# A change to a kernel

A Trainium2 kernel in raw Bass. Each change is traced through the code before it is run; then its result is given, and at the end why.

## The inputs

From the reference program:

~~~python
D_MODEL = 2048
BATCH = 1
SEQ = 256
DEPTH = 1
CHUNK = 64
Q_BLOCK = 128
N_MIXERS = 3
RMS_EPS = 1e-6
SB_HEADS = 16
SB_HEAD_DIM = D_MODEL // SB_HEADS
HG_HEADS = 16
HG_KEY_DIM = D_MODEL // HG_HEADS
HG_VAL_DIM = D_MODEL // HG_HEADS
HG_WIDTH = HG_HEADS * HG_KEY_DIM
MLA_HEADS = 16
MLA_NOPE = 128
MLA_ROPE = 64
MLA_V = 128
MLA_Q_RANK = 768
MLA_KV_RANK = 512
ROPE_THETA = 10000.0
D_FF = 4 * D_MODEL
LEFT_CHUNKS = 8
BAND = LEFT_CHUNKS + 1
MIX_WIDTH = D_MODEL
ATTN_WIDTH = MIX_WIDTH // 2
POOL_WIDTH = MIX_WIDTH - ATTN_WIDTH
HEAD_DIM = 128
N_HEADS = ATTN_WIDTH // HEAD_DIM
REL_CLIP = 128
POOL_WINDOWS = (2, 4, 8, 16)
N_POOL_GROUPS = len(POOL_WINDOWS)
POOL_GROUP = POOL_WIDTH // N_POOL_GROUPS
IN_WIDTH = 3 * ATTN_WIDTH + POOL_WIDTH
D_FF_2 = 5632
CONV_WIDTH = 3
NORM_EPS = 1e-6
_drawn_inputs = setup_inputs
def setup_inputs(seed=0):
    out = dict(first_inputs(seed))
    for name, value in second_inputs(seed + 1).items():
        if name != "x":
            out[name + "_2"] = value
    return out
def setup_inputs(seed=0):
    import zlib
    import numpy as np
    out = dict(_drawn_inputs(seed))
    spreads = {}
    factors = {'norm_mix': 3.372,
     'norm_mlp': 2.848,
     'pre_mix_g_2': 3.315,
     'rel_bias_2': 4.647,
     'pool_scale_2': 3.78,
     'post_mix_g_2': 3.456,
     'pre_ffn_g_2': 3.311,
     'conv_b_2': 6.974,
     'post_ffn_g_2': 4.804}
    for name, (base, spread) in spreads.items():
        noise = np.random.default_rng([zlib.crc32(name.encode()), seed]).standard_normal(out[name].shape)
        drawn = base * np.exp(spread * noise) if base else spread * noise
        out[name] = __import__('jax').numpy.asarray(drawn.astype(out[name].dtype))
    for name, factor in factors.items():
        out[name] = (out[name] * factor).astype(out[name].dtype)
    return out
~~~

## The kernel

This version passes the check below. Parts that the changes do not touch are left out, as marked.

~~~python
import concourse.bass as bass
from concourse import mybir
from contextlib import ExitStack
F32 = mybir.dt.float32
F32R = mybir.dt.float32r
ALU = mybir.AluOpType
ACT = mybir.ActivationFunctionType
MAX_X = mybir.AxisListType.X
KT = 16
TOK = 256
STRIP = 512
NRAW = 6
NW = 5
# ... lines 14 to 22 left out
class Plan:
    def __init__(self, sem):
        self.sem, self.sems, self.count = sem, {}, {}
        self.steps, self.later_steps, self.at = [], {}, 0
        self.pieces = []
    def done(self, name, by=1):
        if name not in self.sems:
            self.sems[name], self.count[name] = self.sem(f"s_{name}"), 0
        self.count[name] += by
        return self.sems[name], self.count[name]
    def step(self, kind, **kw):
        self.steps.append(dict(kind=kind, **kw))
        return self.steps[-1]
    def after(self, i, job, ahead=False):
        jobs = self.later_steps.setdefault(i, [])
        jobs.insert(0 if ahead else len(jobs), job)
    def later(self, n, job):
        i, left = self.at, 4 * n
        while left > 0:
            i += 1
            left -= QUARTERS.get(self.pieces[i]["kind"], 4) if i < len(self.pieces) else 4
        self.after(i, job)
# ... lines 45 to 51 stand in the diff
    def side_set():
        assert not taken
        return 2
    ident0, tri0, ones0 = done("const_set"), done("const_set"), done("const_set")
    ident, tri = done("const_cut"), done("const_cut")
    step("consts", set=(ident0, tri0, ones0), cut=(ident, tri))
# ... lines 58 to 72 left out
    def strip(w, col, ks, mov, tiles, evac, koff=0):
        first = len(p.pieces)
        strips[0] += 1
        for n, kp in enumerate(ks):
            src = (w, "rows", kp * 256, col)
# ... lines 78 to 80 left out
    def strip_pair(w, s4, ks, tail, mov, tiles, evacs, koff=0, sevens=(), fold=None, lead=None):
        plain = [kp for kp in ks if kp not in sevens]
        first, n = len(p.pieces), len(plain) - tail
# ... lines 84 to 101 left out
    def seven(w, s4, kp, mov, tiles, pair, koff, m, opens, fold):
        for i, kind in enumerate(("s0", "s1", "s2", "s3")):
            src = (w, "rows", kp * 256, (s4 + i) * STRIP) if i < 2 else None
            p.pieces.append(dict(src=src, shape=2, mov=mov, kt=2 * (kp - koff), tiles=tiles, kind=kind, m=m, first=False,
                                 opens=opens, last=False, evac=None, early=None, strip=None, pair=pair,
                                 fold=fold if i == 3 else None, closes=fold is not None))
    def squares(n, buf, need, odd="T1"):
        name = odd if n % 2 else "E"
        sq, half = done("sq_squared"), done("sq_halved")
        quart = done("sq_quartered") if n else None
        total = done("sq_total")
        step("squares", n=n, src=buf, buf=name, need=need, free=list(free[name]), zs_free=list(free["zs"]),
             sq=sq, half=half, quart=quart, total=total, before=st.get("total") if n else None)
        free[name] = [total]
        st["total"] = total
    def rms(name, col):
        s = side_set()
        total, mean, root = done("rms_total"), done("rms_mean"), done("rms_root")
        rec, sq, prod = done("rms_rec"), done("rms_rec"), done("rms_rec")
        r, scaled = done("rms_r"), done("rms_r")
        step("rms", set=s, col=col, need=st["total"], free=list(free[f"set{s}"]), ones=ones0,
             total=total, mean=mean, root=root, rec=rec, sq=sq, prod=prod, r=r, scaled=scaled)
        free["zs"], free[f"set{s}"] = [total], [mean]
        st[name + "c"] = scaled
    mixed_tokens = {}
# ... lines 127 to 133 stand in the diff
            mixed_tokens[mov, j] = lo
        return d[3]
    def fold_into(to, s4, fresh=False):
# ... lines 137 to 143 stand in the diff
                st["fold", s4], st["fold", s4 + 1] = marks[-1], marks[-1]
                taken.clear()
            later(1, second)
        return f
    def row_squares(n, need, gained=False):
        sq = [done("row_squared") for t in range(2)]
        step("row_squares", n=n, need=need, gained=gained, t0_free=list(free["T0"]), done=sq)
        free["T0"], st["rows_sq"] = [sq[1]], sq[1]
        return sq
    def row_norm(into):
        total, mean, root = done("row_total"), done("rms_mean"), done("rms_root")
        rec, sq, prod, r = done("rms_rec"), done("rms_rec"), done("rms_rec"), done("rms_r")
        step("row_norm", need=st["rows_sq"], total=total, mean=mean, root=root, rec=rec, sq=sq, prod=prod, r=r)
        st[into] = r
    def row_pair():
        total, mean = done("row_total", 2), done("rms_mean", 2)
        first = dict(root=done("rms_root"), rec=done("rms_rec"), sq=done("rms_rec"), prod=done("rms_rec"), r=done("rms_r"))
# ... lines 161 to 169 left out
        hi = [done("tile_hi") for j in range(4)]
# ... lines 171 to 175 left out
    def move_rows(n, gain_name, need, behind=4):
# ... lines 177 to 193 left out
    def trip(s, k, n, how, col, need, landed_to, behind=4):
# ... lines 195 to 209 left out
        def landed():
            first, *others = st["landing"]
            st["landing"] = []
            first()
            for job in others:
                job()
# ... lines 216 to 220 left out
    def common(s, k, need=()):
        copied, summed = done("low_copied"), done("low_added")
# ... lines 223 to 225 left out
    def evac_qk(which, g, col, rname):
        n = next_trip()
        def f(s, k):
            def landed(moved):
                turned = done("qk_turned")
                step("turn_strip", to="qk", g=g, which=which, need=[moved, *free[f"qk{g % 2}"], *(free["QK1"] if g == 1 else [])],
                     done=turned)
                free["T0"] = [turned]
                st["k" if which else "q", g] = turned
# ... lines 235 to 254 left out
    def sb_scores(g):
        def f():
# ... lines 257 to 263 left out
            def halves():
# ... lines 265 to 289 left out
    first = {}
    for g in range(4):
        for which, name in enumerate("qk"):
# ... lines 293 to 299 left out
    for g in range(4):
        at = first["v", g] + (7 if g else 12)
# ... lines 302 to 304 left out
    def evac_rows(s4, gain_name=None, more=None):
        def f(s, k):
            added = [done("rows_added") for t in range(2)]
# ... lines 308 to 336 left out
    for s4 in (0, 2):
        strip_pair("sb_w_o", s4, ALL8, 0 if s4 else 2, "oHL1", oHL_tiles, [evac_rows(s4, "mlp"), evac_rows(s4 + 1, "mlp")])
    hid_tiles = [None] * 24
    def evac_relu(t0, mixed):
        n = next_trip()
        def f(s, k):
            def landed(moved):
                turned = done("hid_turned")
                step("turn_strip", to="T1", need=[moved, *free["T1"]], done=turned)
                free["T0"], free["T1"] = [turned], [turned]
                later(1, lambda: high(turned))
# ... lines 348 to 359 left out
    def load_bias(s, k):
        loaded, cut = done("bias", 16), done("bias_cut")
# ... lines 362 to 369 left out
    at = 0
# ... lines 371 to 375 left out
        for s4 in (0, 2):
# ... lines 377 to 390 left out
    def evac_pool(u):
        n = next_trip()
        def f(s, k):
            def landed(moved):
                turned = done("win_turned")
                step("turn_strip", to="E", need=[moved, *free["E"]], done=turned)
                free["T0"] = [turned]
                rounds = []
                for i in range(2 * u + 2):
                    rounds.append((done("win_added"), done("win_copied")))
                step("windows", u=u, turned=turned, w_free=list(free["qk1"]), rounds=rounds)
                last = list(rounds[-1])
                free["E"], free["qk1"] = last, last
                later(5 if u == 0 else 8, lambda: means(last))
# ... lines 405 to 426 left out
    def pool_piece(j):
        p.pieces.append(dict(src=("pool_w_2", "groups", 2 * j, 0), shape=4, mov="oHL2", kt=4 * j, tiles=pool_tiles,
                             kind="P", first=True, last=True, evac=evac_mix(j), early=None, strip=None))
# ... lines 430 to 479 left out
    def evac_mixed(s4):
        def f(s, k):
# ... lines 482 to 500 left out
            added = {}
# ... lines 502 to 533 left out
    for s4 in (0, 2):
# ... lines 535 to 539 left out
    def evac_conv(j, which, t0, last):
        n = next_trip()
        def f(s, k):
            name = "E" if which else "zs"
            def landed(moved):
                u = done("conv_turned")
                step("turn_strip", to="T1", need=[moved, *free["T1"]], done=u)
                free["T0"] = [u]
                free["T1"] = [u]
                later(1, lambda: newest(u))
# ... lines 550 to 562 left out
            def gated(c):
# ... lines 564 to 570 left out
                def halves():
# ... lines 572 to 590 left out
    def evac_y(c, s4):
        def f(s, k):
# ... lines 593 to 597 left out
            for t in range(2):
# ... lines 599 to 610 left out
                total, part = done("row_total"), done("row_total")
# ... lines 612 to 619 left out
                step("y_last", total=total, part=part, mean=mean, root=root, rec=rec, prod=prod, r=r, parts=parts,
                     squared=st["yq", t], staged=(lo_sem, len(p.pieces)), **side, **kw)
        return f
    def gain_rows():
        st["g_row"] = done("gain_rows", 16)
        step("row_of_gains", name="last", need=[(mm_sem, p.at + 1)], done=st["g_row"])
    at = 0
    for c, n in enumerate((6, 5)):
# ... lines 628 to 632 left out
        for s4 in (0, 2):
            i = strip_pair("w_down_2", s4, tuple(range(2 * at, 2 * (at + n))), 0 if s4 else 2, "hid2", hid_tiles,
                           [evac_y(c, s4), evac_y(c, s4 + 1)], koff=2 * at,
                           sevens=(2 * at, 2 * at + 1, 2 * at + 4) if c == 0 or s4 == 0 else (),
                           fold=fold_into("xn", s4, fresh=c == 0), lead=4 if s4 else 2 * n - 5)
# ... lines 638 to 640 left out
        at += n
    N = len(p.pieces)
    raw = [done(f"raw{i}", 0)[0] for i in range(NRAW)]
    hi_sem, lo_sem, mm_sem, row0_sem = (done(n, 0)[0] for n in ("w_hi", "w_lo", "mm", "mm_row0"))
    p.raw, p.hi, p.lo, p.mm, p.row0, p.N = raw, hi_sem, lo_sem, mm_sem, row0_sem, N
    loaded = [i for i in range(N) if p.pieces[i]["src"]]
    raw_of = {i: r for r, i in enumerate(loaded)}
    def load(r):
        if r < len(loaded):
            step("load", i=loaded[r], slot=r % NRAW, need=(lo_sem, loaded[r - NRAW] + 1) if r >= NRAW else None, done=raw[r % NRAW])
    def landed(i):
        return raw[raw_of[i] % NRAW], 16 * (raw_of[i] // NRAW + 1)
# ... lines 653 to 664 stand in the diff
    def split(i):
        if i < 8:
            first_tiles(2 * i, 2 * i + 2)
        if i < 3:
            step("split_half", i=i, t=0, loaded=half[i][0], hi=half[i][1], lo=half[i][2])
            step("split_half", i=i, t=1, loaded=(raw[i], 16), hi=(hi_sem, i + 1), lo=(lo_sem, i + 1))
            load_x_rest(i)
            load(raw_of[i] + NRAW)
        elif i < N and p.pieces[i]["kind"][0] == "s":
            sums_and_split(i)
        elif i < N:
            step("split", i=i, part="N", slot=raw_of[i] % NRAW, loaded=landed(i), used=(mm_sem, i - NW + 1) if i >= NW else None,
                 hi=(hi_sem, i + 1), lo=(lo_sem, i + 1))
            load_x_rest(i)
            load(raw_of[i] + NRAW)
# ... lines 680 to 707 left out
    for i in range(N):
        q = p.pieces[i]
        p.at = i
# ... lines 711 to 713 left out
        need = []
# ... lines 715 to 737 left out
        if i < N - HELD:
            step("products", i=i, need=need, lo=(lo_sem, i + 1), rows=(0, 1), row0=q["kind"] == "N" and q["last"],
# ... lines 740 to 744 left out
        else:
            step("products", i=i, need=need, lo=(lo_sem, i + 1), rows=(0,), row0=q["last"], half=None)
# ... lines 747 to 759 left out
        p.at = i
# ... lines 761 to 764 left out
def build(nc, A, out):
    with ExitStack() as ctx:
        def sb(name, shape, dt=F32):
            return ctx.enter_context(nc.sbuf_tensor(name, shape, dt))
        xN = sb("xN", [128, 2, 2048])
        QK = sb("QK", [128, 4096])
# ... lines 771 to 773 left out
        T0 = sb("T0", [128, 4, TOK])
        T1 = sb("T1", [128, 4, TOK])
        zs = sb("zs", [128, 1536])
# ... lines 777 to 788 left out
        def area(*specs):
            with ExitStack() as phase:
                return [phase.enter_context(nc.sbuf_tensor(n, sh, dt)) for n, sh, dt in specs]
        E_lo, = area(("E_lo", [128, 1536], F32R))
        E = sb("E", [128, 1536])
# ... lines 794 to 797 left out
        g_row, = area(("g_row", [128, 2048], F32))
        sb("front", [128, 8192])
        A1, vb1, oHL1 = attention_area(1)
        xT, = area(("xT", [128, KT, TOK], F32))
        E_hi, = area(("E_hi", [128, 2, 1536], F32R))
        hid1, hidMix1 = area(("hid1", [128, 24, 2 * TOK], F32R), ("hidMix1", [128, 3, 4, TOK], F32R))
        A2, vb2, oHL2 = attention_area(2)
# ... lines 805 to 811 stand in the diff
        mT = QK[:, :].rearrange("p (t q) -> p t q", t=KT)
        W0, W1 = mT[:, 8:12, :], mT[:, 12:16, :]
        Bt = vb2[:, :].rearrange("p (h k) -> p h k", h=8)
        vbv = {n: v[:, :].rearrange("p (j t n) -> p j t n", j=2, t=2) for n, v in ((1, vb1), (2, vb2))}
        oHLs = {1: oHL1, 2: oHL2}
        rawv = raw[:, :].rearrange("p (s n) -> p s n", s=NRAW)
        stage = raw[:, 0:4096].rearrange("p (t n) -> p t n", t=2)
        Z3 = zs[:, :].rearrange("p (h q) -> p h q", h=4)
        Z4 = zs[:, 0:1024].rearrange("p (t q) -> p t q", t=4)
        E4 = E[:, 0:1024].rearrange("p (t q) -> p t q", t=4)
        passed = nc.dram_tensor("passed_rows", (4, 256, STRIP), F32, kind="Internal").ap()
        passed_probs = nc.dram_tensor("passed_probs", (2, 128, 1536), F32, kind="Internal").ap()
        probs = E[:, :].rearrange("p (a h b n) -> p h b a n", a=4, h=4, b=3)
        moved_probs = zs[:, :].rearrange("p (c n) -> p c n", c=4)
        prob_blocks = zs[:, :].rearrange("p (c m n) -> p m c n", c=4, m=12)
        moved_rows = E[:, 0:1024].rearrange("p (c n) -> p c n", c=8)
        moved_blocks = E[:, 0:1024].rearrange("p (c j n) -> p j c n", c=8, j=4)
# ... lines 829 to 846 left out
        pieces, N = p.pieces, p.N
# ... lines 848 to 853 left out
            return xT[:, 4 * q:4 * q + 4, :]
        def attention_weights(g, blk, h, b, n):
            if blk == 1:
                return A1[:, g % 2, :, :].rearrange("p h n -> p (h n)").rearrange("p (b h q) -> p b h q", b=3, h=4)[:, b:b + n, h, :]
            return A2[:, g % 2, h, b * 128:(b + n) * 128]
        def x_chunk(c):
# ... lines 860 to 868 stand in the diff
            d = halves[:, 0:n * 4 * 128].rearrange("p (k c q) -> p k c q", k=n, c=4)
            return d, mixes[st["mov"]][:, st["k"]:st["k"] + n, :, 0:128], mixes[st["mov"]][:, st["k"]:st["k"] + n, :, 128:256]
        def source(q):
            w, how, at, col = q["src"]
            if how == "rows":
                return A[w][0][at:at + 256, col:col + STRIP].rearrange("(t p) n -> p t n", p=128)
            return A[w][0][at:at + 2].rearrange("g (t p) n -> p (g t) n", p=128)
        def sync_program(e):
            made = {}
            sent = 0
            for st in p.steps:
                k = st["kind"]
# ... lines 881 to 883 left out
                elif k == "load_rows":
                    t, cs = st["c"] // 4, slice(st["c"] % 4 * STRIP, (st["c"] % 4 + 1) * STRIP)
# ... lines 886 to 908 left out
                elif k == "move_probs":
                    e.wait_ge(*st["need"])
                    e.dma_start(passed_probs[st["g"]], E[:, :]).then_inc(st["passed"][0], 16)
# ... lines 912 to 915 left out
                elif k == "load_half":
                    i, t = st["i"], st["t"]
                    w, _, at, col = pieces[i]["src"]
                    e.dma_start(rawv[:, i, t * STRIP:(t + 1) * STRIP],
                                A[w][0][at + 128 * t:at + 128 * (t + 1), col:col + STRIP]).then_inc(st["done"][0], 16)
                elif k == "load_conv":
                    e.dma_start(conv[:, :, :].rearrange("p j n -> p (j n)"), A["conv"]).then_inc(st["done"][0], 16)
                elif k == "load":
# ... lines 924 to 927 left out
                    e.dma_start(dst, source(pieces[i])).then_inc(st["done"], 16)
                elif k == "y_last":
                    t = st["t"]
                    for b, _, _, made in st["parts"]:
                        sent += 16
                        if t == 0 or b != 1:
                            cs = slice(b * 512, (b + 1) * 512)
                            e.wait_ge(*made)
                            e.dma_start(out[0, t * 128:(t + 1) * 128, cs], stage[:, t, cs]).then_inc(p.out, 16)
            e.wait_ge(p.out, sent)
        def scalar_program(e):
            def low_copy(st):
# ... lines 940 to 942 left out
                e.activation(Z4, ps[st["set"]][:, :, TOK:2 * TOK], ACT.Copy).then_inc(st["copied"][0], 1)
            for st in p.steps:
# ... lines 945 to 947 left out
                elif k == "fold":
# ... lines 949 to 951 left out
                    e.activation(wsum[:, 0, :], ps[2][:, 3, :], ACT.Copy).then_inc(st["copied"][0], 1)
# ... lines 953 to 967 left out
                elif k == "split_half":
                    i, c = st["i"], slice(st["t"] * STRIP, (st["t"] + 1) * STRIP)
                    e.wait_ge(*st["loaded"])
                    e.activation(Wh[:, i, c], rawv[:, i, c], ACT.Copy).then_inc(st["hi"][0], 1)
                elif k == "split":
                    i = st["i"]
                    e.wait_ge(*st["loaded"])
                    if st["used"]:
                        e.wait_ge(*st["used"])
                    src, c = to_split(st)
                    e.activation(Wh[:, i % NW, c], src, ACT.Copy).then_inc(st["hi"][0], 1)
# ... lines 979 to 982 left out
                elif k == "squares":
                    for t in st["need"] + st["free"]:
                        e.wait_ge(*t)
                    e.activation(square_buf[st["buf"]], xT4(st["src"][1]), ACT.Square).then_inc(st["sq"][0], 1)
                elif k == "row_squares":
                    cs = slice(st["n"] * STRIP, (st["n"] + 1) * STRIP)
                    sums = gained_sums if st["gained"] else row_sums
                    for t in st["t0_free"]:
                        e.wait_ge(*t)
                    for t in range(2):
                        e.wait_ge(*st["need"][t])
                        e.activation(junk[:, t * 512:(t + 1) * 512], xN[:, t, cs], ACT.Square,
                                     accum_out=sums[:, t, st["n"]:st["n"] + 1]).then_inc(st["done"][t][0], 1)
# ... lines 996 to 1007 left out
                elif k == "row_of_gains":
                    name, dst = {"final": ("final_norm", final_row), "mixed": ("post_mix_g_2", mixed_row[:, :]),
                                 "last": ("post_ffn_g_2", g_row[:, :])}[st["name"]]
                    src = bass.AP(tensor=A[name].tensor, offset=0, ap=[[0, 128], [1, 2048]])
# ... lines 1012 to 1054 left out
                elif k == "sb_scores":
# ... lines 1056 to 1061 left out
                    e.activation(E[:, :], three(st["set"]), ACT.Abs).then_inc(st["ab"][0], 1)
                    e.wait_ge(*st["ab"])
                    e.activation(E[:, :], E[:, :], ACT.Exp, scale=-1.0).then_inc(st["ex"][0], 1)
                    e.wait_ge(*st["ex"])
                    e.activation(E[:, :], E[:, :], ACT.Ln, bias=1.0).then_inc(st["ln"][0], 1)
                elif k == "sb_halves":
                    for t in st["need"]:
                        e.wait_ge(*t)
                    e.activation(E_hi[:, st["g"] % 2, :], E[:, :], ACT.Copy).then_inc(st["hi"][0], 1)
# ... lines 1071 to 1078 left out
                elif k == "hid_high":
                    e.wait_ge(*st["need"])
                    e.activation(hid1[:, st["t0"]:st["t0"] + 4, 0:TOK], T1[:, :, :], ACT.Copy).then_inc(st["hi"][0], 1)
                elif k == "load_bias":
                    e.wait_ge(*st["need"])
                    e.dma_start(vb2[:, :], A["rel_band"]).then_inc(st["loaded"][0], 16)
# ... lines 1085 to 1098 left out
                elif k == "sm_exp":
                    e.wait_ge(*st["need"])
                    for c, at in SPANS:
                        for h in range(4):
                            e.activation(Z3[:, h, c], Z3[:, h, c], ACT.Exp, bias=small[:, at + h:at + h + 1],
                                         accum_out=small[:, 8 + at + h:9 + at + h]).then_inc(st["done"][0], 1)
# ... lines 1105 to 1130 left out
                elif k in ("y_sum", "y_last"):
# ... lines 1132 to 1137 left out
                    if k == "y_last":
# ... lines 1139 to 1141 left out
                        for b, gained, scaled, made in st["parts"]:
                            cs = slice(b * 512, (b + 1) * 512)
                            if b == 1 and t == 1:
# ... lines 1145 to 1148 left out
                                e.activation(stage[:, t, cs], ps[st["side"]][:, 0, :], ACT.Copy).then_inc(made[0], 1)
                                e.wait_ge(*made)
# ... lines 1151 to 1156 left out
        def vector_program(e):
            def low_add(st):
                e.wait_ge(*st["copied"])
                for t in st["t1_free"]:
                    e.wait_ge(*t)
                e.tensor_tensor(T1[:, :, :], ps[st["set"]][:, :, 0:TOK], Z4, ALU.add).then_inc(st["summed"][0], 1)
# ... lines 1163 to 1172 left out
            for st in p.steps:
# ... lines 1174 to 1187 left out
                elif k == "split_half":
                    i, c = st["i"], slice(st["t"] * STRIP, (st["t"] + 1) * STRIP)
                    e.wait_ge(*st["hi"])
                    e.tensor_tensor(Wl[:, i, c], rawv[:, i, c], Wh[:, i, c].bitcast(F32), ALU.subtract).then_inc(st["lo"][0], 1)
                elif k == "split":
                    i = st["i"]
                    e.wait_ge(*st["hi"])
                    src, c = to_split(st)
                    e.tensor_tensor(Wl[:, i % NW, c], src, Wh[:, i % NW, c].bitcast(F32), ALU.subtract).then_inc(st["lo"][0], 1)
                elif k == "weight_sums":
                    a, b = [rawv[:, st[n], :].rearrange("p (t n) -> p t n", t=2) for n in "ab"]
# ... lines 1199 to 1210 stand in the diff
                    even, odd = src[:, 0, 0:st["n"], :], src[:, 1, 0:st["n"], :]
                    for t in st["need"]:
                        e.wait_ge(*t)
                    e.tensor_tensor(d[:, :, 1, :], even[:, :, 0:128], even[:, :, 128:256], ALU.subtract).then_inc(st["d"][0][0], 1)
                    e.tensor_tensor(d[:, :, 0, :], even[:, :, 128:256], odd[:, :, 128:256], ALU.subtract).then_inc(st["d"][1][0], 1)
                    e.wait_ge(*st["d"][0])
# ... lines 1217 to 1224 left out
                elif k in ("fold", "fold_rest"):
                    x = xN if st["to"] == "xN" else xn
                    a, b = [slice((st["s4"] + i) * STRIP, (st["s4"] + i + 1) * STRIP) for i in range(2)]
                    P, m = ps[2], st["marks"]
                    if k == "fold":
                        e.wait_ge(*st["copied"])
                        e.tensor_tensor(wsum[:, 0, :], P[:, 0, :], wsum[:, 0, :], ALU.add).then_inc(m[0][0], 1)
                        if st["fresh"]:
                            e.tensor_copy(x[:, 0, a], P[:, 0, :]).then_inc(m[1][0], 1)
                            e.wait_ge(*m[0])
                            e.tensor_tensor(x[:, 1, a], P[:, 2, :], wsum[:, 0, :], ALU.add).then_inc(m[2][0], 1)
                        else:
                            e.tensor_tensor(x[:, 0, a], x[:, 0, a], P[:, 0, :], ALU.add).then_inc(m[1][0], 1)
                            e.wait_ge(*m[0])
                            e.tensor_tensor(wsum[:, 1, :], P[:, 2, :], wsum[:, 0, :], ALU.add).then_inc(m[2][0], 1)
                            e.tensor_tensor(wsum[:, 2, :], P[:, 1, :], wsum[:, 0, :], ALU.subtract).then_inc(m[3][0], 1)
                    elif st["fresh"]:
                        e.tensor_tensor(x[:, 0, b], P[:, 1, :], wsum[:, 0, :], ALU.subtract).then_inc(m[3][0], 1)
                        e.wait_ge(*m[2])
                        e.tensor_tensor(x[:, 1, b], P[:, 1, :], x[:, 1, a], ALU.subtract).then_inc(m[4][0], 1)
                    else:
                        e.wait_ge(*m[3])
                        e.tensor_tensor(wsum[:, 0, :], P[:, 1, :], wsum[:, 1, :], ALU.subtract).then_inc(m[4][0], 1)
                        e.tensor_tensor(x[:, 1, a], x[:, 1, a], wsum[:, 1, :], ALU.add).then_inc(m[5][0], 1)
                        e.tensor_tensor(x[:, 0, b], x[:, 0, b], wsum[:, 2, :], ALU.add).then_inc(m[6][0], 1)
                        e.wait_ge(*m[4])
                        e.tensor_tensor(x[:, 1, b], x[:, 1, b], wsum[:, 0, :], ALU.add).then_inc(m[7][0], 1)
                elif k == "rms":
                    mean, r, y, h = moments(slice(0, 2))
                    col = cols[st["col"]]
                    e.wait_ge(*st["total"])
# ... lines 1256 to 1259 left out
                elif k == "row_norm":
                    mean, r, y, h = moments(slice(0, 2))
                    total, col = rs[:, 22:24], cols["b"]
                    e.wait_ge(*st["need"])
                    e.tensor_reduce(total, row_sums[:, :, :], MAX_X, ALU.add).then_inc(st["total"][0], 1)
                    e.wait_ge(*st["total"])
                    e.tensor_scalar(mean, total, 1.0 / 2048, EPS, ALU.mult, ALU.add).then_inc(st["mean"][0], 1)
                    newton(st, col, slice(0, 2), st["sq"])
                elif k == "row_pair":
# ... lines 1269 to 1271 left out
                    total, gained_total = rs[:, 22:24], rs2[:, 12:14]
                    e.wait_ge(*st["need"])
                    e.tensor_reduce(total, row_sums[:, :, :], MAX_X, ALU.add).then_inc(st["total"][0], 1)
                    e.tensor_reduce(gained_total, gained_sums[:, :, :], MAX_X, ALU.add).then_inc(st["total"][0], 1)
                    e.wait_ge(*st["total"])
                    e.tensor_scalar(mean, total, 1.0 / 2048, EPS, ALU.mult, ALU.add).then_inc(st["mean"][0], 1)
                    e.tensor_scalar(gained, gained_total, 1.0 / 2048, None, ALU.mult).then_inc(st["mean"][0], 1)
                    newton(st["first"], a, slice(0, 2), st["first"]["sq"])
                    e.wait_ge(*st["first"]["r"])
# ... lines 1281 to 1307 left out
                elif k == "sb_weights":
# ... lines 1309 to 1311 left out
                    e.tensor_tensor(dst, zs[:, :], three(st["set"]), ALU.subtract).then_inc(st["diff"][0], 1)
# ... lines 1313 to 1330 left out
                        e.tensor_tensor(xN[:, t, cs], xN[:, t, cs], final_row[:, cs], ALU.mult).then_inc(st["done"][t][0], 1)
                elif k == "turn_blocks":
                    for t in st["need"]:
                        e.wait_ge(*t)
                    e.transpose(T1[:, :, :], moved_blocks).then_inc(st["turned"][0], 1)
# ... lines 1336 to 1407 left out
                elif k == "sm_max":
                    e.wait_ge(*st["need"])
                    for c, at in SPANS:
                        e.tensor_reduce(small[:, at:at + 4], Z3[:, :, c], MAX_X, ALU.max).then_inc(st["top"][0], 1)
# ... lines 1412 to 1434 left out
                elif k == "part_sums":
                    total = rs[:, 22:24]
                    e.wait_ge(*st["need"])
                    e.tensor_reduce(total, row_sums[:, :, 0:3], MAX_X, ALU.add).then_inc(st["total"][0], 1)
                    e.wait_ge(*st["total"])
                    e.tensor_scalar(total, total, 1.0 / 2048, EPS, ALU.mult, ALU.add).then_inc(st["part"][0], 1)
                elif k == "mixed_norm":
                    mean, r, y, h = moments(slice(0, 2))
                    e.wait_ge(*st["sq"][1])
                    e.wait_ge(*st["part"])
# ... lines 1445 to 1447 left out
                elif k == "conv_older":
                    C = E4 if st["which"] else Z4
                    n0 = st["which"] * 44 + 4 * st["j"]
                    for d, marks in ((1, st["d1"]), (2, st["d2"])):
                        for a in range(2):
                            m = st["m0"] + a
                            e.wait_ge(*(st["c"][m] if d == 1 else st["d1"][a]))
                            e.scalar_tensor_tensor(out=C[:, m, d:TOK], in0=T1[:, m, 0:TOK - d],
                                                   scalar=conv[:, 2 - d, n0 + m:n0 + m + 1], in1=C[:, m, d:TOK], op0=ALU.mult,
                                                   op1=ALU.add).then_inc(marks[a][0], 1)
# ... lines 1458 to 1460 left out
                    e.tensor_tensor(E4, E4, Z4, ALU.mult).then_inc(st["done"][0], 1)
# ... lines 1462 to 1476 left out
                elif k in ("y_sum", "y_last"):
# ... lines 1478 to 1480 left out
                    total = rs[:, 22 + t:23 + t]
                    if k == "y_last":
                        e.wait_ge(*st["squared"])
                        e.tensor_reduce(total, row_sums[:, t, 0:3], MAX_X, ALU.add).then_inc(st["total"][0], 1)
                        e.wait_ge(*st["total"])
                        e.tensor_scalar(total, total, 1.0 / 2048, EPS, ALU.mult, ALU.add).then_inc(st["part"][0], 1)
# ... lines 1487 to 1490 left out
                    if k == "y_last":
# ... lines 1492 to 1497 left out
                        e.wait_ge(*st["part"])
# ... lines 1499 to 1501 left out
                        e.tensor_scalar(total, mean, -0.5, None, ALU.mult).then_inc(st["prod"][0], 1)
# ... lines 1503 to 1506 left out
                        e.scalar_tensor_tensor(out=h, in0=y, scalar=total, in1=y, op0=ALU.mult, op1=ALU.mult).then_inc(st["prod"][0], 1)
# ... lines 1508 to 1511 left out
                        for b, gained, _, made in st["parts"]:
                            if b != 1:
                                bs = slice(b * 512, (b + 1) * 512)
                                e.wait_ge(*gained)
                                y_gained = (stage if b == s4 else xn)[:, t, bs]
                                e.scalar_tensor_tensor(out=stage[:, t, bs], in0=y_gained, scalar=cols["a"][:, half],
                                                       in1=xN[:, t, bs], op0=ALU.mult, op1=ALU.add).then_inc(made[0], 1)
        def pool_program(e):
            def keep_past(buf, done):
                for b in (0, 2):
# ... lines 1522 to 1530 stand in the diff
                    e.wait_ge(*st["set"][0])
                    e.affine_select(out=ident[:, :], in_=ident[:, :], compare_op=ALU.not_equal, fill=1.0, base=0,
                                    pattern=[[-1, 128]], channel_multiplier=1).then_inc(st["cut"][0][0], 1)
                    e.wait_ge(*st["set"][1])
                    e.affine_select(out=tri[:, :], in_=tri[:, :], compare_op=ALU.is_ge, fill=0.0, base=0,
                                    pattern=[[-1, 128]], channel_multiplier=1).then_inc(st["cut"][1][0], 1)
                elif k == "squares":
# ... lines 1538 to 1541 left out
                    if st["n"] == 0:
                        for t in st["zs_free"]:
                            e.wait_ge(*t)
                        e.tensor_tensor(Z4[:, 0, :], B[:, 0, :], B[:, 1, :], ALU.add).then_inc(st["total"][0], 1)
                    else:
# ... lines 1547 to 1549 left out
                        e.tensor_tensor(Z4[:, 0, :], Z4[:, 0, :], B[:, 0, :], ALU.add).then_inc(st["total"][0], 1)
# ... lines 1551 to 1556 left out
                elif k == "windows":
# ... lines 1558 to 1560 left out
                    src = E4
                    for i, (added, copied) in enumerate(st["rounds"]):
# ... lines 1563 to 1565 left out
                        e.tensor_tensor(dst[:, a:4, sh:TOK], src[:, a:4, sh:TOK], src[:, a:4, 0:TOK - sh],
                                        ALU.add).then_inc(added[0], 1)
                        e.tensor_copy(dst[:, a:4, 0:sh], src[:, a:4, 0:sh]).then_inc(copied[0], 1)
                        e.wait_ge(*added)
                        e.wait_ge(*copied)
                        src = dst
# ... lines 1572 to 1576 left out
                elif k == "y_last":
                    t = st["t"]
                    for b, _, scaled, made in st["parts"]:
                        if b == 1 and t == 0:
                            cs = slice(b * 512, (b + 1) * 512)
                            e.wait_ge(*scaled)
                            e.tensor_tensor(stage[:, t, cs], stage[:, t, cs], xN[:, t, cs], ALU.add).then_inc(made[0], 1)
        def tensor_program(e):
# ... lines 1585 to 1588 left out
            def row_products(q, row, P):
                wh, wl, mov, kt = Wh[:, q["n"] % NW, :], Wl[:, q["n"] % NW, :], movs[q["mov"]], q["kt"]
                for t in range(2):
                    c = slice(t * 512, (t + 1) * 512)
                    hi = mov[:, kt + t, row * 128:(row + 1) * 128]
                    lo = mov[:, kt + t, TOK + row * 128:TOK + (row + 1) * 128]
# ... lines 1595 to 1598 left out
            def seven_products(q):
                wh, wl = Wh[:, q["n"] % NW, :], Wl[:, q["n"] % NW, :]
                even, odd, mix = movs[q["mov"]][:, q["kt"], :], movs[q["mov"]][:, q["kt"] + 1, :], mixes[q["mov"]][:, q["m"], :, :]
                a, b, side = ps[q["set"][0]], ps[q["set"][1]], ps[2]
                halves_of = {"a11": (even, 0, TOK), "a12": (odd, 0, TOK), "a22": (odd, 128, TOK + 128),
                             **{f"d{c}": (mix[:, c, :], 0, 128) for c in range(4)}}
                terms = {"s0": (("a11", side[:, 0, :], q["opens"], True), ("a12", a[:, 0, :], False, False)),
# ... lines 1606 to 1611 stand in the diff
                    mm(P, x[:, h:h + 128], wh[:, c], starts, False)
                    mm(P, x[:, h:h + 128], wl[:, c], False, False)
                    m = mm(P, x[:, l:l + 128], wh[:, c], False, ends and q["closes"])
                return m
            def half_products(q, P, half):
                wh, wl, mov, kt = Wh[:, q["n"] % NW, :], Wl[:, q["n"] % NW, :], movs[q["mov"]], q["kt"]
                for t in range(2):
                    e.wait_ge(*half[t])
                    c = slice(t * 512, (t + 1) * 512)
                    for row in range(2):
                        hi = mov[:, kt + t, row * 128:(row + 1) * 128]
                        lo = mov[:, kt + t, TOK + row * 128:TOK + (row + 1) * 128]
                        mm(P[:, row, :], hi, wh[:, c], q["first"] and t == 0, False)
# ... lines 1625 to 1627 left out
            def turn_tiles(st):
                for t in st["need"]:
                    e.wait_ge(*t)
                for i in st["tiles"]:
                    j = 4 * st["n"] + i
                    if st["added"]:
                        e.wait_ge(*st["added"][min(i, len(st["added"]) - 1)])
# ... lines 1635 to 1638 left out
            def early_products(q, P):
                wh, wl, mov, kt, early = Wh[:, q["n"] % NW, :], Wl[:, q["n"] % NW, :], movs[q["mov"]], q["kt"], q["early"]
# ... lines 1641 to 1655 left out
            def group_products(q, P):
                wh, wl, mov, kt = Wh[:, q["n"] % NW, :], Wl[:, q["n"] % NW, :], movs[q["mov"]], q["kt"]
# ... lines 1658 to 1665 left out
            for st in p.steps:
                k = st["kind"]
                if k == "products":
# ... lines 1669 to 1676 left out
                    P = ps[q["set"]]
# ... lines 1678 to 1694 left out
                elif k == "rms":
                    P = ps[st["set"]]
# ... lines 1697 to 1702 left out
                    m.then_inc(st["total"][0], 1)
# ... lines 1704 to 1762 left out
        block = ctx.enter_context(nc.Block())
# ... lines 1764 to 1819 left out
~~~

## The check

Each version is built for the chip and then run in the instruction-level simulator with its race detector on. The run must end, and the outputs must be finite and agree with the reference within bounds. A version can fail by a data race, a semaphore race, a deadlock, NaN or inf, wrong values, a read of memory that it has not written, or a refusal by the build. The simulator fills memory that was never written with NaN and refuses most reads of bytes that still belong to an earlier tile.

## Change 1, to the kernel above

~~~diff
--- before.py
+++ after.py
@@ -45,7 +45,7 @@
 def plan_program(sem):
     p = Plan(sem)
     step, done, after, later = p.step, p.done, p.after, p.later
-    free = {n: [] for n in ("QK1", "T0", "T1", "E", "zs", "set0", "set1", "set2", "mT", "qk0", "qk1", "v0", "v1", "A0", "A1", "sums")}
+    free = {n: [] for n in ("QK1", "T0", "T1", "E", "zs", "set0", "set1", "set2", "mT", "qk0", "qk1", "v0", "v1", "A0", "A1", "sums", "sum0", "sum2", "grouped")}
     st = {}
     now = [0]
     taken = []
@@ -127,7 +127,7 @@
     def mix_tokens(mov, src, k, n, need):
         d = [done("token_mixed") for c in range(4)]
         hi, lo = done("mixed_hi"), done("mixed_lo")
-        step("mix_tokens", mov=mov, src=src, k=k, n=n, need=[*need, *free["sums"]], d=d, hi=hi)
+        step("mix_tokens", mov=mov, src=src, k=k, n=n, need=[*need, *free["sums"], *free["grouped"]], d=d, hi=hi)
         free["sums"] = [lo]
         later(1, lambda: step("mix_low", mov=mov, k=k, n=n, hi=hi, lo=lo))
         for j in range(k, k + n):
@@ -137,7 +137,7 @@
         def f(sets, k):
             copied = done("fold_copied")
             marks = [done("folded") for i in range(5 if fresh else 8)]
-            step("fold", to=to, s4=s4, k=k, sums_free=list(free["sums"]), copied=copied, marks=marks, fresh=fresh)
+            step("fold", to=to, s4=s4, k=k, sums_free=[*free["sums"], *free["grouped"]], copied=copied, marks=marks, fresh=fresh)
             def second():
                 step("fold_rest", to=to, s4=s4, marks=marks, fresh=fresh)
                 free["sums"], free["set2"] = [marks[-1]], [marks[-1]]
@@ -653,12 +653,18 @@
     def sums_and_split(i):
         q, n = p.pieces[i], int(p.pieces[i]["kind"][1])
         if n == 0:
-            made = {m: done("weights_added") for m in (1, 3, 2, 4)}
-            step("weight_sums", a=raw_of[i] % NRAW, b=raw_of[i + 1] % NRAW, need=[landed(i), landed(i + 1), *free["sums"]], made=made)
-            free["sums"] = [(lo_sem, i + 4)]
-            for m in (1, 2, 3):
-                p.pieces[i + m]["made"] = made[(3, 2, 4)[m - 1]]
-        step("split", i=i, part=q["kind"], slot=raw_of.get(i, 0) % NRAW, loaded=landed(i) if n == 0 else q["made"],
+            at = 2 * (q["m"] % 2)
+            first, added, right = done("first_landed", 16), done("second_added", 16), done("right_added", 16)
+            step("add_loads", i=i, at=at, b=raw_of[i + 1] % NRAW, b_landed=landed(i + 1), need=[*free["sums"], *free[f"sum{at}"]],
+                 first=first, added=added, right=right)
+            made = [done("weights_added") for m in range(2)]
+            step("weight_sums", at=at, a=raw_of[i] % NRAW, b=raw_of[i + 1] % NRAW,
+                 need=[added, landed(i), landed(i + 1), *free["sums"], *free["grouped"]], made=made)
+            free[f"sum{at}"], free["grouped"] = [(lo_sem, i + 3)], [(lo_sem, i + 4)]
+            for m, token in zip((1, 2, 3), (right, *made)):
+                p.pieces[i + m]["made"] = token
+                p.pieces[i + m]["sum_at"] = at
+        step("split", i=i, part=q["kind"], at=q.get("sum_at"), slot=raw_of.get(i, 0) % NRAW, loaded=landed(i) if n == 0 else q["made"],
              used=(mm_sem, i - NW + 1), hi=(hi_sem, i + 1), lo=(lo_sem, i + 1))
         if i in raw_of:
             load(raw_of[i] + NRAW)
@@ -805,7 +811,7 @@
         mixed_row, = area(("mixed_row", [128, 2048], F32))
         hid2, hidMix2 = area(("hid2", [128, 24, 2 * TOK], F32R), ("hidMix2", [128, 3, 4, TOK], F32R))
         sb("back", [128, 24 * 2 * TOK + 3 * 4 * TOK])
-        wsum = sb("wsum", [128, 3, STRIP])
+        wsum = sb("wsum", [128, 4, STRIP])
         halves = wsum[:, :, :].rearrange("p j n -> p (j n)")
         xn = QK[:, :].rearrange("p (t n) -> p t n", t=2)
         qk = QK[:, :].rearrange("p (g w h q) -> p g w h q", g=2, w=2, h=4)
@@ -860,9 +866,10 @@
             return xT[:, 2 * c:2 * c + 2, :].rearrange("p t q -> p (t q)")
         def to_split(st):
             if st["part"] == "s2":
-                return halves[:, 0:2 * STRIP], slice(0, 2 * STRIP)
+                at = st["at"] // 2
+                return halves[:, at * STRIP:(at + 2) * STRIP], slice(0, 2 * STRIP)
             if st["part"] == "s3":
-                return halves[:, 2 * STRIP:3 * STRIP], slice(0, STRIP)
+                return halves[:, 3 * STRIP:4 * STRIP], slice(0, STRIP)
             return rawv[:, st["slot"], :], slice(0, 2 * STRIP)
         def mixed_rows(st):
             n = st["n"]
@@ -1199,12 +1206,9 @@
                     made = st["made"]
                     for t in st["need"]:
                         e.wait_ge(*t)
-                    e.tensor_tensor(wsum[:, 0, :], a[:, 0, :], b[:, 0, :], ALU.add).then_inc(made[1][0], 1)
-                    e.tensor_tensor(b[:, 0, :], b[:, 0, :], b[:, 1, :], ALU.add).then_inc(made[3][0], 1)
-                    e.wait_ge(*made[1])
-                    e.tensor_tensor(wsum[:, 1, :], wsum[:, 0, :], b[:, 1, :], ALU.add).then_inc(made[2][0], 1)
-                    e.wait_ge(*made[2])
-                    e.tensor_tensor(wsum[:, 2, :], wsum[:, 1, :], a[:, 1, :], ALU.add).then_inc(made[4][0], 1)
+                    e.tensor_tensor(wsum[:, 1, :], wsum[:, st["at"], :], b[:, 1, :], ALU.add).then_inc(made[0][0], 1)
+                    e.wait_ge(*made[0])
+                    e.tensor_tensor(wsum[:, 3, :], wsum[:, 1, :], a[:, 1, :], ALU.add).then_inc(made[1][0], 1)
                 elif k == "mix_tokens":
                     d, hi, lo = mixed_rows(st)
                     src = (T1[:, :, :] if st["src"] == "T1" else E4).rearrange("p (k t) q -> p t k q", t=2)
@@ -1522,9 +1526,20 @@
                     v = buf[:, b * 512:(b + 1) * 512].rearrange("p (h q) -> p h q", h=4)
                     e.affine_select(out=v, in_=v, compare_op=ALU.is_gt, fill=0.0, base=0, pattern=[[0, 4], [1, 128]],
                                     channel_multiplier=-1).then_inc(done[0], 1)
+            def block(i, t):
+                return source(pieces[i])[:, t, :]
             for st in p.steps:
                 k = st["kind"]
-                if k == "consts":
+                if k == "add_loads":
+                    for t in st["need"]:
+                        e.wait_ge(*t)
+                    i, total = st["i"], wsum[:, st["at"], :]
+                    e.dma_start(total, block(i, 0)).then_inc(st["first"][0], 16)
+                    e.wait_ge(*st["b_landed"])
+                    e.dma_start(rawv[:, st["b"], 0:STRIP], block(i + 1, 1), accum_op=ALU.add).then_inc(st["right"][0], 16)
+                    e.wait_ge(*st["first"])
+                    e.dma_start(total, block(i + 1, 0), accum_op=ALU.add).then_inc(st["added"][0], 16)
+                elif k == "consts":
                     e.memset(ident[:, :], 0.0).then_inc(st["set"][0][0], 1)
                     e.memset(tri[:, :], 1.0).then_inc(st["set"][1][0], 1)
                     e.memset(ones[:, :], 1.0).then_inc(st["set"][2][0], 1)
@@ -1606,6 +1621,8 @@
                          "s1": (("d1", side[:, 2, :], q["opens"], True), ("d3", b[:, 0, :], q["opens"], False)),
                          "s2": (("d0", side[:, 1, :], q["opens"], True), ("d2", side[:, 3, :], q["opens"], True)),
                          "s3": (("a22", a[:, 1, :], False, False),)}[q["kind"]]
+                if q["kind"] == "s2" and q["sum_at"]:
+                    terms = terms[::-1]
                 for t, (name, P, starts, ends) in enumerate(terms):
                     c = slice(t * 512, (t + 1) * 512)
                     x, h, l = halves_of[name]
~~~

### Trace

1. Hunks in order.
 - `free` gains "sum0", "sum2" and "grouped".
 - `mix_tokens` and `fold` also wait on `free["grouped"]`.
 - `sums_and_split` plans a new `add_loads` step with three semaphores (`first_landed`, `second_added`, `right_added`), leaves two vector sums, and sets `sum_at` on pieces i+1 to i+3.
 - `wsum` goes from [128, 3, 512] to [128, 4, 512] F32.
 - `to_split` moves s2 to rows `at/2`, `at/2+1` and s3 to row 3.
 - The vector `weight_sums` keeps only its last two adds.
 - The pool program issues three DMAs per group, two of them accumulating.
 - `seven_products` reverses the s2 terms when `sum_at` is nonzero.

2. Arithmetic. Let a0, a1 be the blocks of piece i and b0, b1 those of piece i+1. The old code made wsum0 = a0+b0, b0 := b0+b1, wsum1 = wsum0+b1 and wsum2 = wsum1+a1. The new code fetches a0 into `wsum[:, at]`, accumulates `block(i + 1, 0)` = b0 there, and accumulates `block(i + 1, 1)` = b1 into the left half of raw slot b. The vector then makes row 1 = row at + b1 and row 3 = row 1 + a1. The four values are the same.

3. Layout of s2. For m=0, at=0, and `halves[:, 0:1024]` is rows 0, 1, with d0 on the first half and d2 on the second. For m=1, at=2, and the slice 512:1536 is rows 1, 2. Row 1 must go with d2, and `terms = terms[::-1]` pairs d2 with t=0 and d0 with t=1. For m=2, at=0 again. The banks side 1 and side 3 travel with their terms. s3 reads 1536:2048, which is row 3. `q["sum_at"]` is read only when the kind is s2, and the loop sets it for that piece.

4. Operands. The accumulating DMAs are issued from `e` in the pool program. The Trainium skill's DMA page ties accumulation to GpSimd (SWDGE), so the engine is right. The source is the same F32 DRAM that the HWDGE `load` copies without a cast, and each block is [128, 512] on both sides. The name `block` is local to the pool program. `wsum` grows by 2048 bytes per partition; the total cannot be formed from the printed lines.

5. Is each accumulate apart from other accesses of its bytes? `added` follows `e.wait_ge(*st["first"])`, so the plain write of row at has landed. `right` follows `e.wait_ge(*st["b_landed"])`, so the raw load has landed. `weight_sums` reads b1 and a1, not b0, so it does not meet `right`. The s1 split waits on `right` through `q["made"]`. The slot's next load waits for lo of piece i+1, after that split. These bytes are ordered.

6. Reuse of the rows. Group 2 (at=0) waits `free["sum0"]` = lo ≥ i0+3, after the s2 split of group 0 read rows 0 and 1. Group 1's `weight_sums` writes rows 1 and 3 after `free["grouped"]` = lo ≥ i0+4, past the s3 split. Fold and mix wait on both lists. An `add_loads` planned after a fold waits `marks[-1]`, and all marks count on the one semaphore `folded`, so that value includes the earlier reads of rows 1 and 2. No byte race is found.

7. Deadlock? `add_loads` waits for landed loads, for sums and for lo values of the last group with the same `at`. Those steps are planned earlier, and the lo values depend on products before that point. No cycle appears in the printed lines.

8. The new semaphores. `done` keeps one semaphore per name, so group 0's `right` wants 16, group 1's 32, group 2's 48, all on `s_right_added`; the same holds for `s_second_added`. The skill's DMA page says that when two DMAs in flight share one semaphore, a wait for the earlier can be filled by the later's early increments, and that two DMAs on one queue are not ordered at completion. Can group 1's `right` be issued before group 0's has landed?

9. Run the pool queue. Group 0: issue first0, wait b_landed0, issue right0, wait first0 ≥ 16, issue added0. Nothing there waits for right0 or added0. Group 1: wait `free["sums"]`, unchanged by group 0 because `free["sums"] = [(lo_sem, i + 4)]` was removed; wait `free["sum2"]`, which names only an earlier at=2 group or is empty. Issue first1, wait b_landed1, issue right1, wait first1, issue added1. In the old code the whole of group 0 preceded group 1 through `sums`; that wait went with the removed line, and `grouped` was given to `weight_sums`, not to `add_loads`.

10. Could b_landed1 carry the order? Load r waits `(lo_sem, loaded[r - NRAW] + 1)` with NRAW = 6. If group 0 uses raw indices r0 and r0+1 and group 1 follows directly with r0+2 and r0+3, b1's load waits for the lo of index r0-3, a piece before group 0. That gives no order. Four or more plain loads between the groups would make b1's load wait for lo of group 0's s1 or a later piece, which follows right0 and added0. The order of groups inside `strip_pair` stands in left-out lines, so the spacing cannot be settled. `sevens=(2*at, 2*at+1, 2*at+4)` with three groups and two alternating rows fits closely placed groups.

11. Effect when groups are close: the s1 split of group 0 waits `s_right_added` ≥ 16 while right0 and right1 both post +1s. Ten from one and six from the other meet it, and then `rawv[b]` is read while right0 still writes. `weight_sums` waits `second_added` ≥ 16, which all groups share too, but added1 is issued only after the pool's wait on first1, which was itself issued after added0 on the same queue and posts its +1 on all 16 engines. `first_landed` is free of this exposure, since first1 is issued after the pool's wait on first0. Groups 0 and 2 are ordered by lo ≥ i0+3, whose s1 split waited on right0 and whose vector sum waited on added0.

12. Weighing. Values, layout, PSUM terms and byte reuse all close. What remains open in the printed waits is two accumulating DMAs of neighbouring groups on one semaphore, with a wait that either can fill; only unseen spacing could close it. The forecast is that the detector reports a semaphore race on `s_right_added` or `s_second_added`, ahead of any wrong value. A pass stays possible if plain loads separate the groups.

Verdict before the run: it fails with a semaphore race (chance of passing: 39 in 100).

### Result

The version failed with a semaphore race.

~~~text
SemaphoreRace: Activation (I-3504) waits for semaphore $173 s_right_added >= 160, which can be met by Pool (I-9117) (incremented it to 160) and also by Pool (I-9124) (incremented it to 176): on hardware the wait may pass after either.
~~~

## Trying a fix

Steps 9 to 11 found this fault: with s_right_added shared, Activation's I-3504, waiting for 160, belongs to the tenth group. Pool's I-9117 reaches 160, while the eleventh group's I-9124 reaches 176 without being ordered after that wait.

~~~diff
--- before.py
+++ after.py
@@ -655,5 +655,5 @@
         if n == 0:
             at = 2 * (q["m"] % 2)
-            first, added, right = done("first_landed", 16), done("second_added", 16), done("right_added", 16)
+            first, added, right = done("first_landed", 16), done(f"second_added{at}", 16), done(f"right_added{at}", 16)
             step("add_loads", i=i, at=at, b=raw_of[i + 1] % NRAW, b_landed=landed(i + 1), need=[*free["sums"], *free[f"sum{at}"]],
                  first=first, added=added, right=right)
~~~

Groups with equal `at` are ordered: `add_loads` waits `free[f"sum{at}"]`, lo of i+3, and the s1 and s2 splits behind it already passed the `right` and `added` waits. Neighbours with different `at` no longer share a count. `first_landed` is ordered by the pool's own wait. The patch adds two semaphores, and a space or byte fault in left-out lines could still show, but a pass is likely. Chance of passing: 85 in 100.

The patched version passed the check.

The pass confirms the naming by `at`: the reported race is gone, though the patched version was not run on a chip. The patch cures the fault, adds no wait and keeps the change's overlap. `second_added{at}` was not tested alone. The forecast's "Neighbours with different `at` no longer share a count" is too wide: they still share `done("first_landed", 16)`, which is safe because Pool waits on `first` before the next group, so no other place needs mending.

## Why change 1 failed

The rule stands in the message and in the Trainium skill's DMA page: two DMAs in flight on one semaphore can fill each other's count, and data can then be read stale. The fault is therefore real on a chip. The earlier kernel made these sums with vector adds and had no accumulating DMAs for them, and its `free["sums"] = [(lo_sem, i + 4)]` kept neighbouring groups apart.

The trace in hindsight. The forecast was right. Steps 8 and 9 decided it, and both hold. The close of step 5, "These bytes are ordered.", is false for this version: it rests on the s1 split's wait for `right`, which the next group's DMA can meet, as step 11 itself says. Step 10 left the spacing of groups open because those lines of `strip_pair` are left out; the result settles it for one neighbouring pair, which nothing kept apart. Step 11 also named `s_second_added`, which the patched version splits by the same `at` naming, and it rightly held `first_landed` free of the fault.

To carry over. When a change issues a new DMA per group on a semaphore shared by all groups, check that something, directly or through other waits, orders the next group's DMA after one group's completion, above all where the change also removes an ordering token between groups. Where nothing does, give the DMAs that can be in flight together separate semaphores, as the patch does.
